# A change to a kernel

A Trainium2 kernel in Tile for eight cores. Each change is traced through the code before it is run; then its result is given, and at the end why.

## The inputs

From the reference program:

~~~python
D_MODEL = 2048
BATCH = 1
SEQ = 256
DEPTH = 1
W_RWKV = D_MODEL // 4
HEAD_DIM_RWKV = 64
N_HEADS_RWKV = W_RWKV // HEAD_DIM_RWKV
LORA_DECAY = 64
LORA_ICLR = 64
LORA_VRES = 32
LORA_GATE = 128
RWKV_GN_EPS = 64e-5
W_GDN = D_MODEL // 4
HEAD_DIM_GDN = 128
N_HEADS_GDN = W_GDN // HEAD_DIM_GDN
CONV_WIDTH = 4
GDN_CHUNK = 64
W_DIFF = D_MODEL // 2
HEAD_DIM_DIFF = 64
N_HEADS_DIFF = W_DIFF // (2 * HEAD_DIM_DIFF)
Q_BLOCK = 128
RWKV_COLS = 3 * W_RWKV + LORA_DECAY + LORA_ICLR + LORA_GATE
GDN_COLS = 4 * W_GDN + 2 * N_HEADS_GDN
DIFF_COLS = 3 * W_DIFF
N_IN = RWKV_COLS + GDN_COLS + DIFF_COLS
MIX_WIDTH = W_RWKV + W_GDN + W_DIFF
FFN_HIDDEN = -(-8 * D_MODEL // (3 * 256)) * 256
NORM_EPS = 1e-6
kernel_name = "hybrid_rwkv7_gdn_diffattn_block"
_first_inputs = setup_float32
_narrow_inputs = setup_float32
~~~

The reference program's inputs, by name, type and shape, before any split over the cores:

~~~text
x: bfloat16 [1, 256, 2048]
attn_norm_w: bfloat16 [1, 2048]
w_in: bfloat16 [1, 2048, 6920]
w_vres_a: bfloat16 [0, 2048, 32]
mu_rwkv: bfloat16 [1, 1792]
mu_vres: bfloat16 [0, 32]
rwkv_w0: bfloat16 [1, 512]
rwkv_w_lora_b: bfloat16 [1, 64, 512]
rwkv_a0: bfloat16 [1, 512]
rwkv_a_lora_b: bfloat16 [1, 64, 512]
rwkv_g_lora_b: bfloat16 [1, 128, 512]
rwkv_v0: bfloat16 [0, 512]
rwkv_v_lora_b: bfloat16 [0, 32, 512]
rwkv_k_k: bfloat16 [1, 512]
rwkv_k_a: bfloat16 [1, 512]
rwkv_r_k: bfloat16 [1, 8, 64]
rwkv_ln_w: bfloat16 [1, 512]
rwkv_ln_b: bfloat16 [1, 512]
gdn_conv_w: bfloat16 [1, 4, 1536]
gdn_A_log: bfloat16 [1, 4]
gdn_dt_bias: bfloat16 [1, 4]
gdn_norm_w: bfloat16 [1, 128]
diff_q_norm_w: bfloat16 [1, 64]
diff_k_norm_w: bfloat16 [1, 64]
diff_lambda_q1: bfloat16 [1, 64]
diff_lambda_k1: bfloat16 [1, 64]
diff_lambda_q2: bfloat16 [1, 64]
diff_lambda_k2: bfloat16 [1, 64]
diff_subln_w: bfloat16 [1, 128]
w_out: bfloat16 [1, 2048, 2048]
ffn_norm_w: bfloat16 [1, 2048]
w_ffn_in: bfloat16 [1, 2048, 11264]
w_ffn_out: bfloat16 [1, 5632, 2048]
~~~

## The kernel

This version passes the check below. Parts that the changes do not touch are left out, as marked.

~~~python
import math
import concourse.tile as tile
import concourse.bass as bass
from concourse import mybir
BF = mybir.dt.bfloat16
FH = mybir.dt.float16
F32 = mybir.dt.float32
AF = mybir.ActivationFunctionType
ALU = mybir.AluOpType
AX = mybir.AxisListType
G8 = [list(range(8))]
KAP = 0.5 * math.exp(-0.5)
NEG = -1.0e30
ET = mybir.EngineType
MS = {ET.Activation}
def input_shard_spec():
    M = ("core_a", "core_b", "hbm")
    return {"w_out": (None, None, M), "w_ffn_out": (None, None, M)}
class K:
    pass
def tri_solve(nc, k, S, L, LT, G, nm):
    mm = nc.tensor.matmul
    sh = [128, G, 128]
    v = nc.vector
    res = []
    def bc(m):
        return m[:].unsqueeze(1).to_broadcast(sh)
    def sq(name):
        return S(sh, BF, nm + name, tag=nm + "ts", bufs=10)
    def prod(a, b, name, add=None, eng=None):
        ps = k.P()
        for g in range(G):
            mm(ps[:, g * 128:(g + 1) * 128], lhsT=a[:, g, :], rhs=b[:, g, :], start=True, stop=True)
        o = sq(name)
        pv = ps[:, 0:G * 128].rearrange("p (g t) -> p g t", g=G)
        if add is not None:
            v.tensor_tensor(out=o[:], in0=pv, in1=add[:], op=ALU.add)
        elif eng == "v":
            v.tensor_copy(out=o[:], in_=pv)
        else:
            nc.scalar.copy(out=o[:], in_=pv)
        return o
    D = sq("D"); DT = sq("DT")
    v.tensor_tensor(out=D[:], in0=L, in1=bc(k.bd[16]), op=ALU.mult)
    v.tensor_tensor(out=DT[:], in0=LT, in1=bc(k.bd[16]), op=ALU.mult)
    Lo = {}
    for b in (16, 32, 64):
        Lo[b] = S(sh, BF, nm + f"L{b}")
        nc.gpsimd.tensor_tensor(out=Lo[b][:], in0=L, in1=bc(k.lo[b]), op=ALU.mult)
    D2 = prod(DT, D, "D2"); D2T = prod(D, DT, "D2T", eng="v")
    T = sq("T1"); TT = sq("T1T")
    v.tensor_tensor(out=T[:], in0=D[:], in1=bc(k.identb), op=ALU.add)
    v.tensor_tensor(out=TT[:], in0=DT[:], in1=bc(k.identb), op=ALU.add)
    yield res
    for i in (4, 8):
        nD = prod(D2T, D2, f"D{i}"); nDT = prod(D2, D2T, f"D{i}T")
        nT = prod(D2T, T, f"T{i}", add=T); nTT = prod(D2, TT, f"TT{i}", add=TT)
        D2, D2T, T, TT = nD, nDT, nT, nTT
        yield res
    nT = prod(D2T, T, "T16", add=T); nTT = prod(D2, TT, "TT16", add=TT)
    T, TT = nT, nTT
    yield res
    for b in (16, 32, 64):
        A1 = prod(Lo[b], TT, f"A{b}")
        yield res
        nTT = prod(T, A1, f"M{b}T", add=TT)
        if b < 64:
            T = prod(A1, T, f"M{b}", add=T)
        TT = nTT
        if b < 64:
            yield res
    res.append(TT)
    yield res
def step(g):
    try:
        return next(g)
    except StopIteration:
        return None
def kernel(tc, ins, outs):
    nc = tc.nc
    mm = nc.tensor.matmul
    tabs = {"tanh": [], "tab": None}
    def act(**kw):
        i = nc.scalar.activation(**kw)
        dep = lambda x, y: tc.add_manual_dep(x.ins, y.ins.name, mybir.DependencyInfo(
            mybir.DependencyClass.NoSync, mybir.DependencyReason.DATA), reason="table order")
        if kw["func"] == AF.Tanh:
            tabs["tanh"].append(i)
        elif kw["func"] in (AF.Ln, AF.Exp) and tabs["tab"] is not None:
            dep(i, tabs["tab"])
        return i
    V = nc.vector
    sp = nc.sync.partition_id()
    pid = nc.partition_id()
    kind = sp // 4
    idx = sp % 4
    gp = nc.gpsimd.partition_id()
    gidx = gp % 4
    k = K()
    def snap(eng, e, mx):
        return eng.snap(e, min_val=0, max_val=mx)
    from contextlib import ExitStack
    es = ExitStack()
    with es:
        pool = es.enter_context(tc.sbuf_pool(name="sb", bufs=1))
        pp = es.enter_context(tc.tile_pool(name="ps", bufs=8, space=bass.MemoryType.PSUM))
        def mk(p):
            def S(shape, dt, name, tag=None, bufs=None):
                return p.tile(shape, dt, name=name, tag=tag or name, bufs=bufs)
            return S
        S = mk(pool)
        def P(n=512):
            return pp.tile([128, 512], F32, name="pst", tag="ps")
        def PB(dt=BF):
            return pp.tile([128, 1024], dt, name="pstb", tag="ps")
        k.P = P
        def after(x, y):
            tc.add_manual_dep(x.ins, y.ins.name, mybir.DependencyInfo(mybir.DependencyClass.NoSync, mybir.DependencyReason.DATA), reason="order")
# ... lines 119 to 126 left out
        E = mk(epool)
        xes = ExitStack()
        XP = mk(xes.enter_context(tc.sbuf_pool(name="xp", bufs=1)))
# ... lines 130 to 136 left out
        win = ins["w_in"][0].rearrange("(ko p) n -> p ko n", p=128)
        wb = E([128, 3, 16, 128], BF, "wb")
        wd4 = E([128, 16, 256], BF, "wd4")
        wab = E([128, 16, 5], BF, "wab")
        wdf = E([128, 3, 16, 128], BF, "wdf")
        NA, NB_, NC_, ND = 7, 12, 5, 6
        prA = E([NA, 128], BF, "prA")
        prB = E([NB_, 128], BF, "prB")
        prC = E([NC_, 128], BF, "prC")
        prD = E([ND, 128], BF, "prD")
        scol = snap(nc.sync, idx * 128, 384)
        sd = bass.ds(scol, 128)
        gcol = snap(nc.gpsimd, gidx * 128, 384)
        gd = bass.ds(gcol, 128)
        def prow(eng, t, r, src):
            n = src.shape[0]
            eng.dma_start(out=t[r:r + n, 0:src.shape[1]], in_=src)
        A, SY, GP = nc.scalar, nc.sync, nc.gpsimd
        wlb = E([64, 128], BF, "wlb")
        alb = E([128, 128], BF, "alb")
        glb = E([128, 128], BF, "glb")
        adt = E([128, 2], BF, "adt")
        lqk = E([128, 4, 64], BF, "lqk")
        def win_blk(b, e):
            off = snap(nc.sync, e, 6920 - 128)
            SY.dma_start(out=wb[:, b], in_=win[:, :, bass.ds(off, 128)])
        prow(SY, prA, 3, ins["mu_rwkv"][0, 1536:1792].rearrange("(j c) -> j c", j=2))
        prow(SY, prD, 0, ins["gdn_norm_w"][0:1, :])
        prow(SY, prD, 1, ins["diff_subln_w"][0:1, :])
        off = snap(nc.sync, 1536 + kind * (idx * 128 + 256), 6920 - 256)
        SY.dma_start(out=wd4[:], in_=win[:, :, bass.ds(off, 256)])
        prow(SY, prA, 0, ins["mu_rwkv"][0, 0:1536].rearrange("(j c) -> j c", j=3)[:, sd])
        prow(SY, prA, 5, ins["rwkv_w0"][0:1, sd])
        prow(SY, prA, 6, ins["rwkv_a0"][0:1, sd])
        win_blk(0, 512 + kind * 1792 + idx * 128)
        SY.dma_start(out=wlb[:], in_=ins["rwkv_w_lora_b"][0][:, sd])
        SY.dma_start(out=alb[64:128], in_=ins["rwkv_a_lora_b"][0][:, sd])
        win_blk(1, kind * 2816 + idx * 128)
        for j in range(3):
            prow(SY, prB, 4 * j, ins["gdn_conv_w"][0, :, j * 512:(j + 1) * 512][:, sd])
        off = snap(nc.sync, idx + 3840, 6920 - 5)
        SY.dma_start(out=wab[:], in_=win[:, :, bass.ds(off, 5)])
        win_blk(2, 1024 + kind * 2304 + idx * 128)
        prow(SY, prC, 0, ins["rwkv_k_k"][0:1, sd])
        prow(SY, prC, 1, ins["rwkv_k_a"][0:1, sd])
        SY.dma_start(out=glb[:], in_=ins["rwkv_g_lora_b"][0][:, sd])
        for b in range(3):
            off = snap(nc.sync, sp * 128 + (3848 + b * 1024), 6920 - 128)
            SY.dma_start(out=wdf[:, b], in_=win[:, :, bass.ds(off, 128)])
        g1 = snap(nc.gpsimd, gidx * 1, 3)
        fcol = snap(nc.gpsimd, gp * 2, 14)
        class Late:
            def __init__(self, ref):
                self.ref = ref
            def dma_start(self, **kw):
                after(nc.gpsimd.dma_start(**kw), self.ref)
        def pool_loads(kd, ref):
            GP = Late(ref)
# ... lines 195 to 207 left out
        off = snap(nc.sync, sp * 256, 2048 - 256)
        nc.sync.dma_start(out=xsl[:], in_=ins["x"][0].rearrange("(a p) d -> p a d", p=128)[:, :, bass.ds(off, 256)])
        wfi_src = ins["w_ffn_in"][0].rearrange("(ko p) n -> p ko n", p=128)
        for base, n, dst in ((0, 704, 0), (5632 + 640, 64, 704), (5632, 640, 768)):
# ... lines 212 to 221 left out
        ones = S([128, 128], F32, "ones")
        onesb = S([128, 128], BF, "onesb")
        ident = S([128, 128], F32, "ident")
        asel = nc.gpsimd.affine_select
        k.identb = S([128, 128], BF, "identb")
        identb = k.identb
        identh = S([128, 128], FH, "identh")
        k.bd = {}
        k.lo = {}
        U0 = E([128, 128], BF, "U0")
        U1 = E([128, 128], BF, "U1")
        L0 = E([128, 128], BF, "L0")
        NM = E([128, 128], BF, "NM")
        blkm = E([128, 128], BF, "blkm")
        cen = E([128, 128], BF, "cen")
# ... lines 237 to 243 left out
        blk = k.bd[64]
        def consts(kd):
            k.dl = []
            D_ = k.dl.append
            V.memset(ones[:], 1.0)
            V.memset(onesb[:], 1.0)
            asel(out=ident[:], in_=ones[:], pattern=[[-1, 128]], compare_op=ALU.is_equal, fill=0.0, base=0, channel_multiplier=1)
            V.tensor_copy(out=identb[:], in_=ident[:])
            V.tensor_copy(out=identh[:], in_=ident[:])
            asel(out=U0[:], in_=onesb[:], pattern=[[1, 128]], compare_op=ALU.is_gt, fill=0.0, base=0, channel_multiplier=-1)
            asel(out=U1[:], in_=onesb[:], pattern=[[1, 128]], compare_op=ALU.is_ge, fill=0.0, base=0, channel_multiplier=-1)
            asel(out=L0[:], in_=onesb[:], pattern=[[-1, 128]], compare_op=ALU.is_gt, fill=0.0, base=0, channel_multiplier=1)
            D_(V.tensor_scalar(out=NM[:], in0=U0[:], scalar1=NEG, scalar2=None, op0=ALU.mult))
            for b in (16, 32, 64):
                t0, t1 = btm[b], k.bd[b]
                nb = 128 // b
# ... lines 260 to 263 left out
            for b in (16, 32, 64):
                l = k.lo[b]
                if b < 64:
                    D_(V.tensor_tensor(out=l[:], in0=k.bd[2 * b][:], in1=k.bd[b][:], op=ALU.subtract))
                else:
                    D_(V.tensor_tensor(out=l[:], in0=onesb[:], in1=k.bd[64][:], op=ALU.subtract))
                D_(V.tensor_tensor(out=l[:], in0=l[:], in1=L0[:], op=ALU.mult))
            D_(V.tensor_scalar(out=blkm[:], in0=blk[:], scalar1=1.0 / 64, scalar2=None, op0=ALU.mult))
            D_(V.tensor_tensor(out=cen[:], in0=identb[:], in1=blkm[:], op=ALU.subtract))
            D_(V.memset(onem[:], 1.0 / 128))
            V.memset(cst[:, 0:1], 1e-6)
            V.memset(cst[:, 1:2], 64e-5)
# ... lines 276 to 289 left out
        xT = E([128, 16, 256], FH, "xT")
        ss = E([128, 2, 3], F32, "ss")
        rstd = E([128, 2], F32, "rstd")
        def rms_col(out, s, n):
            nc.gpsimd.tensor_scalar(out=out, in0=s, scalar1=1.0 / n, scalar2=1e-6, op0=ALU.mult, op1=ALU.add)
            return nc.gpsimd.tensor_tensor(out=out, in0=out, in1=cst[:, 4:6], op=ALU.pow)
        def row_bc(col, out, Sx, nm):
            ps = P()
            for a in range(2):
                dg = Sx([128, 128], F32, f"{nm}{a}")
                V.tensor_scalar(out=dg[:], in0=ident[:], scalar1=col[:, a:a + 1], scalar2=None, op0=ALU.mult)
                mm(ps[:, a * 128:(a + 1) * 128], lhsT=ones[:], rhs=dg[:], start=True, stop=True)
            nc.scalar.copy(out=out, in_=ps[:, 0:256])
        def front(kd):
            consts(kd)
            fes = ExitStack()
            XQ = mk(fes.enter_context(tc.sbuf_pool(name="xq", bufs=1)))
# ... lines 307 to 309 left out
            def sqa(a, lo, hi, col):
                act(out=junk[:, 0:hi - lo], in_=xt[:, a, lo:hi], func=AF.Square, accum_out=ss[:, a, col:col + 1])
            def sqv(a, lo, hi, col):
                return V.scalar_tensor_tensor(out=junk2[:, 0:hi - lo], in0=xt[:, a, lo:hi], scalar=1.0, in1=xt[:, a, lo:hi],
                                              op0=ALU.mult, op1=ALU.mult, accum_out=ss[:, a, col:col + 1])
# ... lines 315 to 341 left out
        pvC = E([128, NC_], F32, "pvC")
        pvD = E([128, ND], F32, "pvD")
        def cols(dst, src, n):
            pb = PB()
            after(nc.tensor.transpose(pb[:, 0:n], src[:], identb[0:n, 0:n]), k.lt)
            V.tensor_copy(out=dst[:], in_=pb[:, 0:n])
        z0 = E([128, 5, 260], BF, "z0")
        def proj(ps, w):
            for ko in range(16):
                mm(ps, lhsT=w[:, ko, :], rhs=xT[:, ko, :], start=(ko == 0), stop=(ko == 15))
        def lnexp(out, in_, eps, Sx, nm, bias=0.0):
            l = Sx(list(out.shape), F32, nm, tag="ln", bufs=2)
            act(out=l[:], in_=in_, func=AF.Ln, bias=eps)
            act(out=out, in_=l[:], func=AF.Exp, scale=-0.5, bias=bias)
        def ln_tables():
            t = nc.scalar.preload_act_table_set("natural_log_exp_and_others")
            for i in tabs["tanh"]:
                after(t, i)
            tabs["tab"] = t
        def arm_start():
            tabs["tanh"] = []
            tabs["tab"] = None
        def diff(R):
            lam = R([128, 4], F32, "lam")
            qkw = R([128, 4], F32, "qkw")
            pqk = P()
            proj(pqk[:, 0:256], wdf[:, 0])
            yield
            proj(pqk[:, 256:512], wdf[:, 1])
            sqd = R([128, 512], BF, "sqd")
            act(out=sqd[:], in_=pqk[:], func=AF.Square)
            cols(pvD, prD, ND)
            V.tensor_scalar(out=qkw[:, 0:1], in0=pvD[:, 2:3], scalar1=0.125, scalar2=None, op0=ALU.mult)
            V.tensor_tensor(out=qkw[:, 1:2], in0=pvD[:, 3:4], in1=blk[:, 0:1], op=ALU.mult)
# ... lines 376 to 385 left out
            for a in range(2):
                for ko in range(16):
                    mm(psv[:, a * 128:(a + 1) * 128], lhsT=xT[:, ko, a * 128:(a + 1) * 128], rhs=wdf[:, 2, ko, :],
                       start=(ko == 0), stop=(ko == 15))
            nc.scalar.copy(out=dv[:].rearrange("p a t -> p (a t)"), in_=psv[:, 0:256])
            yield
            qn = R([128, 256], FH, "qn"); kn = R([128, 2, 256], FH, "kn")
            V.scalar_tensor_tensor(out=qn[:], in0=pqk[:, 0:256], scalar=qkw[:, 0:1], in1=rd[:, 0:256], op0=ALU.mult, op1=ALU.mult)
            for m in range(2):
                V.scalar_tensor_tensor(out=kn[:, m], in0=pqk[:, 256:512], scalar=qkw[:, 1 + m:2 + m], in1=rd[:, 256:512],
# ... lines 396 to 456 left out
        def rwkv():
# ... lines 458 to 460 left out
            R = mk(a_es.enter_context(tc.sbuf_pool(name="rw", bufs=1)))
# ... lines 462 to 467 left out
            pr = R([128, 5, 256], BF, "pr")
            def shift(b):
                V.tensor_tensor(out=dz[:, b], in0=z0[:, b, 3:259], in1=z0[:, b, 4:260], op=ALU.subtract)
                V.scalar_tensor_tensor(out=pr[:, b], in0=dz[:, b], scalar=pvA[:, b:b + 1], in1=z0[:, b, 4:260],
                                       op0=ALU.mult, op1=ALU.add)
            pl = P()
            proj(pl[:, 0:256], wd4[:, :, 0:128])
            nc.scalar.copy(out=z0[:, 3, 4:260], in_=pl[:, 0:256])
            shift(3)
            txw = R([64, 256], BF, "txw")
            act(out=txw[:], in_=pr[0:64, 3], func=AF.Tanh)
            pl2 = P()
            proj(pl2[:, 0:256], wd4[:, :, 128:256])
            nc.scalar.copy(out=z0[:, 4, 4:260], in_=pl2[:, 0:256])
            shift(4)
            sg = R([128, 256], BF, "sg")
            act(out=sg[:], in_=pr[:, 4], func=AF.Tanh, scale=0.5)
            V.tensor_scalar(out=sg[:], in0=sg[:], scalar1=0.5, scalar2=0.5, op0=ALU.mult, op1=ALU.add)
            pw = P(); pa = P(); pg = P()
            mm(pw[:, 0:256], lhsT=wlb[:], rhs=txw[:], start=True, stop=True)
            mm(pa[:, 0:256], lhsT=alb[64:128], rhs=pr[64:128, 3], start=True, stop=True)
            thw = R([128, 256], F32, "thw")
            act(out=thw[:], in_=pw[:, 0:256], func=AF.Tanh, scale=0.5, bias=hw0[:, 0:1])
# ... lines 491 to 496 left out
            V.tensor_tensor_scan(out=Ax[:, 1:257], data0=one256[:], data1=thw[:], initial=0.0, op0=ALU.add, op1=ALU.add)
            pkr = P()
            proj(pkr[:, 0:256], wb[:, 0])
            mm(pg[:, 0:256], lhsT=glb[:], rhs=sg[:], start=True, stop=True)
            rc = R([128, 5], F32, "rc")
            axr = Ax[:, 64:65 + 128].rearrange("p (a b) -> p a b", b=129)[:, 0, 0:129:128] if False else None
            for c in range(2):
                V.tensor_scalar(out=rc[:, c:c + 1], in0=Ax[:, 64 + 128 * c:65 + 128 * c], scalar1=KAP, scalar2=None, op0=ALU.mult)
# ... lines 505 to 519 left out
            kkr = R([128, 256], BF, "kkr")
            V.tensor_scalar(out=kkr[:], in0=pr[:, 1], scalar1=pvC[:, 0:1], scalar2=None, op0=ALU.mult)
            sqk = R([128, 256], BF, "sqk")
            V.tensor_tensor(out=sqk[:], in0=kkr[:], in1=kkr[:], op=ALU.mult)
            pkr2 = P()
            proj(pkr2[:, 0:256], wb[:, 1])
            pk = P()
            mm(pk[:, 0:256], lhsT=blk[:], rhs=sqk[:], start=True, stop=True)
            pvp = P()
            proj(pvp[:, 0:256], wb[:, 2])
            rin = R([128, 256], F32, "rin")
            lnexp(rin[:], pk[:, 0:256], epsc, R, "lnk")
            kf = R([128, 256], BF, "kf")
            V.tensor_scalar(out=kf[:], in0=tha[:], scalar1=hka[:, 0:1], scalar2=hka[:, 1:2], op0=ALU.mult, op1=ALU.add)
            V.tensor_tensor(out=kf[:], in0=kf[:], in1=pr[:, 1], op=ALU.mult)
            na = R([128, 256], BF, "na")
            V.tensor_scalar(out=na[:], in0=tha[:], scalar1=-0.5, scalar2=-0.5, op0=ALU.mult, op1=ALU.add)
            gg = R([128, 256], BF, "gg")
            nc.scalar.copy(out=gg[:], in_=pg[:, 0:256])
            ar = R([128, 2, 2, 128], BF, "ar")
            bt = R([128, 2, 128], BF, "bt"); kt = R([128, 2, 128], BF, "kt")
            kk = R([128, 256], BF, "kk")
            V.tensor_tensor(out=kk[:], in0=kkr[:], in1=rin[:], op=ALU.mult)
            V.tensor_tensor(out=ar[:, :, 0], in0=kk[:].rearrange(c2, c=2), in1=E1[:, :, 0:128], op=ALU.mult)
            V.tensor_tensor(out=na[:], in0=na[:], in1=kk[:], op=ALU.mult)
            V.tensor_tensor(out=bt[:], in0=na[:].rearrange(c2, c=2), in1=E2[:], op=ALU.mult)
            V.tensor_tensor(out=kt[:], in0=kf[:].rearrange(c2, c=2), in1=E2[:], op=ALU.mult)
            step(df)
            step(df)
            nc.scalar.copy(out=z0[:, 0, 4:260], in_=pkr2[:, 0:256])
            shift(0)
            V.tensor_tensor(out=ar[:, :, 1], in0=pr[:, 0].rearrange(c2, c=2), in1=E1[:, :, 1:129], op=ALU.mult)
            sh4 = [128, 2, 2, 128]
            LT = R(sh4, BF, "LT"); L = R(sh4, BF, "L")
            RB = R(sh4, BF, "RB"); WT = R(sh4, BF, "WT"); RK = R(sh4, BF, "RK")
            bcm = lambda m: m[:].unsqueeze(1).to_broadcast([128, 2, 128])
            p1s = []
            for h in range(2):
                hs = slice(64 * h, 64 * h + 64)
                p1 = P(); p3 = P()
                for c in range(2):
                    mm(p1[:, c * 256:(c + 1) * 256], lhsT=bt[hs, c], rhs=ar[hs, c], start=True, stop=True)
                    mm(p3[:, c * 128:(c + 1) * 128], lhsT=ar[hs, c, 0], rhs=bt[hs, c], start=True, stop=True)
                v1 = p1[:].rearrange("p (c w t) -> p c w t", c=2, w=2)
                p1s.append(v1)
                V.tensor_tensor(out=LT[:, :, h], in0=v1[:, :, 0], in1=bcm(U0), op=ALU.mult)
                V.tensor_tensor(out=L[:, :, h], in0=p3[:, 0:256].rearrange("p (c t) -> p c t", c=2), in1=bcm(L0), op=ALU.mult)
            g0 = tri_solve(nc, k, R, L[:, 0], LT[:, 0], 2, "s0")
            g1_ = tri_solve(nc, k, R, L[:, 1], LT[:, 1], 2, "s1")
            r0 = step(g0)
            r1 = step(g1_)
            step(df)
            nc.scalar.copy(out=z0[:, 2, 4:260], in_=pvp[:, 0:256])
            step(g0)
            shift(2)
            for h in range(2):
                V.tensor_tensor(out=RB[:, :, h], in0=p1s[h][:, :, 1], in1=bcm(U1), op=ALU.mult)
            step(g1_)
            rk = R([128, 256], BF, "rk")
            V.scalar_tensor_tensor(out=rk[:], in0=pr[:, 0], scalar=pvC[:, 2:3], in1=kf[:], op0=ALU.mult, op1=ALU.mult)
            pbn = P()
            mm(pbn[:, 0:256], lhsT=blk[:], rhs=rk[:], start=True, stop=True)
            vk = R([128, 4, 128], BF, "vk")
            pt = PB()
            for i, s in enumerate((pr[:, 2, 0:128], pr[:, 2, 128:256], kt[:, 0], bt[:, 0])):
                nc.tensor.transpose(pt[:, i * 128:(i + 1) * 128], s, identb[:])
            nc.scalar.copy(out=vk[:].rearrange("p a t -> p (a t)"), in_=pt[:, 0:512])
            step(g0)
            bg = R([128, 256], BF, "bg")
            V.tensor_tensor(out=bg[:], in0=pbn[:, 0:256], in1=pr[:, 2], op=ALU.mult)
            V.scalar_tensor_tensor(out=bg[:], in0=bg[:], scalar=pvC[:, 4:5], in1=gg[:], op0=ALU.add, op1=ALU.mult)
            step(g1_)
            for h in range(2):
                hs = slice(64 * h, 64 * h + 64)
                p2 = P()
                for c in range(2):
                    mm(p2[:, c * 256:(c + 1) * 256], lhsT=kt[hs, c], rhs=ar[hs, c], start=True, stop=True)
                v2 = p2[:].rearrange("p (c w t) -> p c w t", c=2, w=2)
                V.tensor_tensor(out=WT[:, :, h], in0=v2[:, :, 0], in1=bcm(U0), op=ALU.mult)
                V.tensor_tensor(out=RK[:, :, h], in0=v2[:, :, 1], in1=bcm(U1), op=ALU.mult)
                step(df)
                step(g0 if h == 0 else g1_)
            Rc = R([128, 2, 128], BF, "Rc"); X = R([128, 2, 128], BF, "X")
            S0 = R([128, 128], BF, "S0")
            def mmR(c, p):
                for h in range(2):
                    hs = slice(64 * h, 64 * h + 64)
                    mm(p[:, hs], lhsT=WT[:, c, h], rhs=vk[:, c, hs], start=True, stop=(c == 0))
                    if c == 1:
                        mm(p[:, hs], lhsT=ar[:, c, 0], rhs=S0[:, hs], start=False, stop=True)
                nc.scalar.copy(out=Rc[:, c], in_=p[:, 0:128])
            def mmX(c, TT):
                px = P()
                for h in range(2):
                    hs = slice(64 * h, 64 * h + 64)
                    mm(px[:, hs], lhsT=TT[:, h], rhs=Rc[:, c, hs], start=True, stop=True)
                V.tensor_copy(out=X[:, c], in_=px[:, 0:128])
            def mmY(c):
                py = P()
                for h in range(2):
                    hs = slice(64 * h, 64 * h + 64)
                    o = py[hs, 0:128]
                    mm(o, lhsT=vk[:, c, hs], rhs=RK[:, c, h], start=True, stop=False)
                    if c == 1:
                        mm(o, lhsT=S0[:, hs], rhs=ar[:, c, 1], start=False, stop=False)
                    mm(o, lhsT=X[:, c, hs], rhs=RB[:, c, h], start=False, stop=True)
                return py
            def gnorm(c, py):
                cs = slice(c * 128, (c + 1) * 128)
                y = R([128, 128], BF, f"y{c}")
                V.tensor_copy(out=y[:], in_=py[:, 0:128])
                pc = P()
                mm(pc[:, 0:128], lhsT=cen[:], rhs=y[:], start=True, stop=True)
                ys = R([128, 128], BF, f"ys{c}")
                act(out=ys[:], in_=pc[:, 0:128], func=AF.Square)
                tg = R([128, 128], F32, f"tg{c}")
                V.scalar_tensor_tensor(out=tg[:], in0=pc[:, 0:128], scalar=pvC[:, 3:4], in1=gg[:, cs], op0=ALU.mult, op1=ALU.mult)
                yield
                pvv = P()
                mm(pvv[:, 0:128], lhsT=blkm[:], rhs=ys[:], start=True, stop=True)
                rv = R([128, 128], F32, f"rv{c}")
                lnexp(rv[:], pvv[:, 0:128], cst[:, 1:2], R, f"lnv{c}")
                yield
                V.tensor_tensor(out=tg[:], in0=tg[:], in1=rv[:], op=ALU.mult)
                V.tensor_tensor(out=mix[:, 0, cs], in0=tg[:], in1=bg[:, cs], op=ALU.add)
            mmR(0, P())
            n = 0
            while not r0:
                step(g0)
                step(df)
                step(g1_)
            mmX(0, r0[0])
            step(df)
            p0 = P()
            mm(p0[:, 0:128], lhsT=vk[:, 2], rhs=vk[:, 0], start=True, stop=False)
            mm(p0[:, 0:128], lhsT=vk[:, 3], rhs=X[:, 0], start=False, stop=True)
            V.scalar_tensor_tensor(out=S0[:], in0=p0[:, 0:128], scalar=sref[:], in1=blk[:], op0=ALU.mult, op1=ALU.mult)
            while not r1:
                step(g1_)
                step(df)
            gn0 = gnorm(0, mmY(0))
            mmR(1, P())
            step(gn0)
# ... lines 663 to 665 left out
            gn1 = gnorm(1, py1)
            step(gn1)
            step(gn0)
            for _ in df:
                pass
            V.tensor_copy(out=pfn[:], in_=pvD[:, 4:6])
            step(gn1)
            step(gn1)
            a_es.close()
        def gdn():
# ... lines 676 to 678 left out
            R = mk(a_es.enter_context(tc.sbuf_pool(name="gd", bufs=1)))
# ... lines 680 to 700 left out
            def conv(j):
                pc = pcs[j // 2][:, (j % 2) * 256:(j % 2) * 256 + 256]
                for w in range(4):
                    mm(pc, lhsT=dw[:, j * 4 + w], rhs=z0[:, j, 1 + w:257 + w], start=(w == 0), stop=(w == 3))
# ... lines 705 to 730 left out
            GC = R([128, 2, 128], F32, "GC")
# ... lines 732 to 740 left out
            def silu_(out, x, nm):
                t = R([128, 256], F32, "sl" + nm, tag="sl", bufs=2)
                V.tensor_scalar(out=t[:], in0=x, scalar1=-1.0, scalar2=None, op0=ALU.mult)
                V.tensor_tensor(out=t[:], in0=t[:], in1=x, op=ALU.min)
                act(out=t[:], in_=t[:], func=AF.Exp)
                act(out=t[:], in_=t[:], func=AF.Ln, bias=cst[:, 3:4])
                V.scalar_tensor_tensor(out=t[:], in0=x, scalar=0.0, in1=t[:], op0=ALU.min, op1=ALU.subtract)
                act(out=t[:], in_=t[:], func=AF.Exp)
                V.tensor_tensor(out=out, in0=t[:], in1=x, op=ALU.mult)
# ... lines 750 to 767 left out
            V.tensor_tensor(out=kq[:, :, 0], in0=x2[:, 1].rearrange(c2, c=2), in1=rq[:, 256:512].rearrange(c2, c=2), op=ALU.mult)
            V.scalar_tensor_tensor(out=kq[:, :, 1], in0=x2[:, 0].rearrange(c2, c=2), scalar=128 ** -0.5,
                                   in1=rq[:, 0:256].rearrange(c2, c=2), op0=ALU.mult, op1=ALU.mult)
            m1 = R([128, 2, 128], BF, "m1"); m2 = R([128, 2, 128], BF, "m2")
            bcm = lambda m: m[:].unsqueeze(1).to_broadcast([128, 2, 128])
            V.scalar_tensor_tensor(out=m1[:].rearrange("p c t -> p (c t)"), in0=beta[:], scalar=-1.0, in1=dm[:].rearrange("p c t -> p (c t)"),
                                   op0=ALU.mult, op1=ALU.mult)
            V.tensor_tensor(out=m1[:], in0=m1[:], in1=bcm(U0), op=ALU.mult)
            pkk = P()
            for c in range(2):
                mm(pkk[:, c * 256:(c + 1) * 256], lhsT=kq[:, c, 0], rhs=kq[:, c].rearrange("p w t -> p (w t)"), start=True, stop=True)
            vv = pkk[:].rearrange("p (c w t) -> p c w t", c=2, w=2)
            LT = R([128, 2, 128], BF, "LT"); AT = R([128, 2, 128], BF, "AT"); L = R([128, 2, 128], BF, "L")
# ... lines 781 to 877 left out
        F = mk(lpool)
# ... lines 879 to 884 left out
        V.tensor_copy(out=xr[:].rearrange("p a t -> p (a t)"), in_=pb[:, 0:512])
        def send_(cc, i, dst, src, rep):
            inc = cc.remote_dma_broadcast_einops(dst, src, remote_sem=cc.sems[i], repeat=rep)
            cc.wait_inc(cc.sems[i], inc, acquire=[dst])
        with tc.collective(replica_groups=G8, shared_outs=[mixAll[:]], sems=2) as cc:
            for s_ in (1, 0):
# ... lines 891 to 915 left out
        V.tensor_copy(out=xs[:, 512:514], in_=pss[:, 0:2])
        V.tensor_tensor(out=xs[:, 514:516], in0=pss[:, 0:2], in1=xs[:, 512:514], op=ALU.subtract)
# ... lines 918 to 920 left out
        NB = 6
# ... lines 922 to 943 left out
        V.tensor_copy(out=x2t[:].rearrange("p a t -> p (a t)"), in_=pxt[:])
# ... lines 945 to 947 left out
        V.tensor_reduce(out=ssA[:], in_=xsA[1][:, :, 256:260].rearrange("p r a -> p a r"), axis=AX.X, op=ALU.add)
        V.tensor_tensor(out=ssA[:, 0:2], in0=ssA[:, 0:2], in1=ssA[:, 2:4], op=ALU.add)
# ... lines 950 to 972 left out
        def ffn_out(i, tok):
            for b in order[2 * i:2 * i + 2]:
                n = 128 if b < 5 else 64
                for c in range(8):
                    for a in tok:
                        mm(pf[a][:, 0:256], lhsT=actA[i][0:n, c, slot[b] % 2, a * 128:(a + 1) * 128], rhs=wfo[0:n, c, b, :],
                           start=(slot[b] == 0 and c == 0), stop=(slot[b] == 5 and c == 7))
        def send(i):
            send_(cc, 2 + i, actA[i][:], am[:, 2 * i:2 * i + 2], "R p a f -> S p R a f")
# ... lines 982 to 1003 left out
~~~

## The check

Each version is built for the chip and then run in the instruction-level simulator with its race detector on. The run must end, and the outputs must be finite and agree with the reference within bounds. A version can fail by a data race, a semaphore race, a deadlock, NaN or inf, wrong values, a read of memory that it has not written, or a refusal by the build. The simulator fills memory that was never written with NaN and refuses most reads of bytes that still belong to an earlier tile. Tile gives a tile its slot at its first write; tiles of one tag take their slots in the order in which the code first writes them, while other ready work may be reordered; a deadlock over slots is found when the kernel is built.

## Change 1, to the kernel above

~~~diff
--- before.py
+++ after.py
@@ -160,25 +160,25 @@
         def win_blk(b, e):
             off = snap(nc.sync, e, 6920 - 128)
             SY.dma_start(out=wb[:, b], in_=win[:, :, bass.ds(off, 128)])
-        prow(SY, prA, 3, ins["mu_rwkv"][0, 1536:1792].rearrange("(j c) -> j c", j=2))
-        prow(SY, prD, 0, ins["gdn_norm_w"][0:1, :])
-        prow(SY, prD, 1, ins["diff_subln_w"][0:1, :])
+        for j in range(3):
+            prow(SY, prB, 4 * j, ins["gdn_conv_w"][0, :, j * 512:(j + 1) * 512][:, sd])
         off = snap(nc.sync, 1536 + kind * (idx * 128 + 256), 6920 - 256)
         SY.dma_start(out=wd4[:], in_=win[:, :, bass.ds(off, 256)])
+        prow(SY, prA, 3, ins["mu_rwkv"][0, 1536:1792].rearrange("(j c) -> j c", j=2))
+        off = snap(nc.sync, idx + 3840, 6920 - 5)
+        SY.dma_start(out=wab[:], in_=win[:, :, bass.ds(off, 5)])
         prow(SY, prA, 0, ins["mu_rwkv"][0, 0:1536].rearrange("(j c) -> j c", j=3)[:, sd])
         prow(SY, prA, 5, ins["rwkv_w0"][0:1, sd])
         prow(SY, prA, 6, ins["rwkv_a0"][0:1, sd])
         win_blk(0, 512 + kind * 1792 + idx * 128)
         SY.dma_start(out=wlb[:], in_=ins["rwkv_w_lora_b"][0][:, sd])
         SY.dma_start(out=alb[64:128], in_=ins["rwkv_a_lora_b"][0][:, sd])
-        win_blk(1, kind * 2816 + idx * 128)
-        for j in range(3):
-            prow(SY, prB, 4 * j, ins["gdn_conv_w"][0, :, j * 512:(j + 1) * 512][:, sd])
-        off = snap(nc.sync, idx + 3840, 6920 - 5)
-        SY.dma_start(out=wab[:], in_=win[:, :, bass.ds(off, 5)])
-        win_blk(2, 1024 + kind * 2304 + idx * 128)
         prow(SY, prC, 0, ins["rwkv_k_k"][0:1, sd])
         prow(SY, prC, 1, ins["rwkv_k_a"][0:1, sd])
+        win_blk(1, kind * 2816 + idx * 128)
+        prow(SY, prD, 0, ins["gdn_norm_w"][0:1, :])
+        prow(SY, prD, 1, ins["diff_subln_w"][0:1, :])
+        win_blk(2, 1024 + kind * 2304 + idx * 128)
         SY.dma_start(out=glb[:], in_=ins["rwkv_g_lora_b"][0][:, sd])
         for b in range(3):
             off = snap(nc.sync, sp * 128 + (3848 + b * 1024), 6920 - 128)
@@ -349,6 +349,11 @@
         def proj(ps, w):
             for ko in range(16):
                 mm(ps, lhsT=w[:, ko, :], rhs=xT[:, ko, :], start=(ko == 0), stop=(ko == 15))
+        def projg(ps, w):
+            for ko in range(16):
+                mm(ps, lhsT=w[:, ko, :], rhs=xT[:, ko, :], start=(ko == 0), stop=(ko == 15))
+                if ko % 4 == 3:
+                    yield
         def lnexp(out, in_, eps, Sx, nm, bias=0.0):
             l = Sx(list(out.shape), F32, nm, tag="ln", bufs=2)
             act(out=l[:], in_=in_, func=AF.Ln, bias=eps)
@@ -365,9 +370,8 @@
             lam = R([128, 4], F32, "lam")
             qkw = R([128, 4], F32, "qkw")
             pqk = P()
-            proj(pqk[:, 0:256], wdf[:, 0])
-            yield
-            proj(pqk[:, 256:512], wdf[:, 1])
+            yield from projg(pqk[:, 0:256], wdf[:, 0])
+            yield from projg(pqk[:, 256:512], wdf[:, 1])
             sqd = R([128, 512], BF, "sqd")
             act(out=sqd[:], in_=pqk[:], func=AF.Square)
             cols(pvD, prD, ND)
@@ -387,6 +391,8 @@
                 for ko in range(16):
                     mm(psv[:, a * 128:(a + 1) * 128], lhsT=xT[:, ko, a * 128:(a + 1) * 128], rhs=wdf[:, 2, ko, :],
                        start=(ko == 0), stop=(ko == 15))
+                    if ko % 8 == 7:
+                        yield
             nc.scalar.copy(out=dv[:].rearrange("p a t -> p (a t)"), in_=psv[:, 0:256])
             yield
             qn = R([128, 256], FH, "qn"); kn = R([128, 2, 256], FH, "kn")
@@ -476,14 +482,7 @@
             shift(3)
             txw = R([64, 256], BF, "txw")
             act(out=txw[:], in_=pr[0:64, 3], func=AF.Tanh)
-            pl2 = P()
-            proj(pl2[:, 0:256], wd4[:, :, 128:256])
-            nc.scalar.copy(out=z0[:, 4, 4:260], in_=pl2[:, 0:256])
-            shift(4)
-            sg = R([128, 256], BF, "sg")
-            act(out=sg[:], in_=pr[:, 4], func=AF.Tanh, scale=0.5)
-            V.tensor_scalar(out=sg[:], in0=sg[:], scalar1=0.5, scalar2=0.5, op0=ALU.mult, op1=ALU.add)
-            pw = P(); pa = P(); pg = P()
+            pw = P(); pa = P()
             mm(pw[:, 0:256], lhsT=wlb[:], rhs=txw[:], start=True, stop=True)
             mm(pa[:, 0:256], lhsT=alb[64:128], rhs=pr[64:128, 3], start=True, stop=True)
             thw = R([128, 256], F32, "thw")
@@ -497,7 +496,6 @@
             V.tensor_tensor_scan(out=Ax[:, 1:257], data0=one256[:], data1=thw[:], initial=0.0, op0=ALU.add, op1=ALU.add)
             pkr = P()
             proj(pkr[:, 0:256], wb[:, 0])
-            mm(pg[:, 0:256], lhsT=glb[:], rhs=sg[:], start=True, stop=True)
             rc = R([128, 5], F32, "rc")
             axr = Ax[:, 64:65 + 128].rearrange("p (a b) -> p a b", b=129)[:, 0, 0:129:128] if False else None
             for c in range(2):
@@ -521,12 +519,8 @@
             V.tensor_scalar(out=kkr[:], in0=pr[:, 1], scalar1=pvC[:, 0:1], scalar2=None, op0=ALU.mult)
             sqk = R([128, 256], BF, "sqk")
             V.tensor_tensor(out=sqk[:], in0=kkr[:], in1=kkr[:], op=ALU.mult)
-            pkr2 = P()
-            proj(pkr2[:, 0:256], wb[:, 1])
             pk = P()
             mm(pk[:, 0:256], lhsT=blk[:], rhs=sqk[:], start=True, stop=True)
-            pvp = P()
-            proj(pvp[:, 0:256], wb[:, 2])
             rin = R([128, 256], F32, "rin")
             lnexp(rin[:], pk[:, 0:256], epsc, R, "lnk")
             kf = R([128, 256], BF, "kf")
@@ -534,71 +528,104 @@
             V.tensor_tensor(out=kf[:], in0=kf[:], in1=pr[:, 1], op=ALU.mult)
             na = R([128, 256], BF, "na")
             V.tensor_scalar(out=na[:], in0=tha[:], scalar1=-0.5, scalar2=-0.5, op0=ALU.mult, op1=ALU.add)
-            gg = R([128, 256], BF, "gg")
-            nc.scalar.copy(out=gg[:], in_=pg[:, 0:256])
             ar = R([128, 2, 2, 128], BF, "ar")
-            bt = R([128, 2, 128], BF, "bt"); kt = R([128, 2, 128], BF, "kt")
+            bt = R([128, 2, 128], BF, "bt")
             kk = R([128, 256], BF, "kk")
             V.tensor_tensor(out=kk[:], in0=kkr[:], in1=rin[:], op=ALU.mult)
             V.tensor_tensor(out=ar[:, :, 0], in0=kk[:].rearrange(c2, c=2), in1=E1[:, :, 0:128], op=ALU.mult)
             V.tensor_tensor(out=na[:], in0=na[:], in1=kk[:], op=ALU.mult)
             V.tensor_tensor(out=bt[:], in0=na[:].rearrange(c2, c=2), in1=E2[:], op=ALU.mult)
-            V.tensor_tensor(out=kt[:], in0=kf[:].rearrange(c2, c=2), in1=E2[:], op=ALU.mult)
-            step(df)
-            step(df)
-            nc.scalar.copy(out=z0[:, 0, 4:260], in_=pkr2[:, 0:256])
-            shift(0)
-            V.tensor_tensor(out=ar[:, :, 1], in0=pr[:, 0].rearrange(c2, c=2), in1=E1[:, :, 1:129], op=ALU.mult)
             sh4 = [128, 2, 2, 128]
             LT = R(sh4, BF, "LT"); L = R(sh4, BF, "L")
             RB = R(sh4, BF, "RB"); WT = R(sh4, BF, "WT"); RK = R(sh4, BF, "RK")
             bcm = lambda m: m[:].unsqueeze(1).to_broadcast([128, 2, 128])
-            p1s = []
-            for h in range(2):
-                hs = slice(64 * h, 64 * h + 64)
-                p1 = P(); p3 = P()
+            def pair(c, a, b, dst, m):
+                p = P()
+                for h in range(2):
+                    hs = slice(64 * h, 64 * h + 64)
+                    mm(p[:, h * 128:(h + 1) * 128], lhsT=a[hs], rhs=b[hs], start=True, stop=True)
+                V.tensor_tensor(out=dst[:, c], in0=p[:, 0:256].rearrange("p (h t) -> p h t", h=2), in1=bcm(m), op=ALU.mult)
+            g_ = []
+            for c in range(2):
+                pair(c, bt[:, c], ar[:, c, 0], LT, U0)
+                pair(c, ar[:, c, 0], bt[:, c], L, L0)
+                g_.append(tri_solve(nc, k, R, L[:, c], LT[:, c], 2, f"s{c}"))
+            g0, g1_ = g_
+            rk = R([128, 256], BF, "rk")
+            vk = R([128, 4, 128], BF, "vk")
+            bg = R([128, 256], BF, "bg")
+            sg = R([128, 256], BF, "sg")
+            gg = R([128, 256], BF, "gg")
+            kt = R([128, 2, 128], BF, "kt")
+            def rest():
+                V.tensor_tensor(out=kt[:], in0=kf[:].rearrange(c2, c=2), in1=E2[:], op=ALU.mult)
+                pr_ = P()
+                yield from projg(pr_[:, 0:256], wb[:, 1])
+                nc.scalar.copy(out=z0[:, 0, 4:260], in_=pr_[:, 0:256])
                 for c in range(2):
-                    mm(p1[:, c * 256:(c + 1) * 256], lhsT=bt[hs, c], rhs=ar[hs, c], start=True, stop=True)
-                    mm(p3[:, c * 128:(c + 1) * 128], lhsT=ar[hs, c, 0], rhs=bt[hs, c], start=True, stop=True)
-                v1 = p1[:].rearrange("p (c w t) -> p c w t", c=2, w=2)
-                p1s.append(v1)
-                V.tensor_tensor(out=LT[:, :, h], in0=v1[:, :, 0], in1=bcm(U0), op=ALU.mult)
-                V.tensor_tensor(out=L[:, :, h], in0=p3[:, 0:256].rearrange("p (c t) -> p c t", c=2), in1=bcm(L0), op=ALU.mult)
-            g0 = tri_solve(nc, k, R, L[:, 0], LT[:, 0], 2, "s0")
-            g1_ = tri_solve(nc, k, R, L[:, 1], LT[:, 1], 2, "s1")
+                    pair(c, kt[:, c], ar[:, c, 0], WT, U0)
+                    yield
+                shift(0)
+                V.tensor_tensor(out=ar[:, :, 1], in0=pr[:, 0].rearrange(c2, c=2), in1=E1[:, :, 1:129], op=ALU.mult)
+                pv_ = P()
+                yield from projg(pv_[:, 0:256], wb[:, 2])
+                nc.scalar.copy(out=z0[:, 2, 4:260], in_=pv_[:, 0:256])
+                shift(2)
+                for c in range(2):
+                    pair(c, bt[:, c], ar[:, c, 1], RB, U1)
+                    yield
+                    pair(c, kt[:, c], ar[:, c, 1], RK, U1)
+                    yield
+                pt = PB()
+                for i, s in enumerate((pr[:, 2, 0:128], pr[:, 2, 128:256], kt[:, 0], bt[:, 0])):
+                    nc.tensor.transpose(pt[:, i * 128:(i + 1) * 128], s, identb[:])
+                nc.scalar.copy(out=vk[:].rearrange("p a t -> p (a t)"), in_=pt[:, 0:512])
+                yield
+                pl2 = P()
+                yield from projg(pl2[:, 0:256], wd4[:, :, 128:256])
+                nc.scalar.copy(out=z0[:, 4, 4:260], in_=pl2[:, 0:256])
+                shift(4)
+                se = R([128, 256], F32, "se")
+                V.tensor_scalar(out=se[:], in0=pr[:, 4], scalar1=-1.0, scalar2=80.0, op0=ALU.mult, op1=ALU.min)
+                act(out=se[:], in_=se[:], func=AF.Exp)
+                yield
+                V.tensor_scalar(out=se[:], in0=se[:], scalar1=1.0, scalar2=None, op0=ALU.add)
+                with nc.allow_low_precision("gate"):
+                    V.reciprocal(out=sg[:], in_=se[:])
+                pg = P()
+                mm(pg[:, 0:256], lhsT=glb[:], rhs=sg[:], start=True, stop=True)
+                nc.scalar.copy(out=gg[:], in_=pg[:, 0:256])
+                yield
+                V.scalar_tensor_tensor(out=rk[:], in0=pr[:, 0], scalar=pvC[:, 2:3], in1=kf[:], op0=ALU.mult, op1=ALU.mult)
+                pbn = P()
+                mm(pbn[:, 0:256], lhsT=blk[:], rhs=rk[:], start=True, stop=True)
+                V.tensor_tensor(out=bg[:], in0=pbn[:, 0:256], in1=pr[:, 2], op=ALU.mult)
+                V.scalar_tensor_tensor(out=bg[:], in0=bg[:], scalar=pvC[:, 4:5], in1=gg[:], op0=ALU.add, op1=ALU.mult)
+                yield
+            def rest_diff():
+                rg = rest()
+                for _ in range(11):
+                    step(rg)
+                    yield
+                while True:
+                    a = next(df, 0)
+                    b = next(rg, 0)
+                    if a == 0 and b == 0:
+                        return
+                    yield
+            fl = rest_diff()
             r0 = step(g0)
             r1 = step(g1_)
-            step(df)
-            nc.scalar.copy(out=z0[:, 2, 4:260], in_=pvp[:, 0:256])
-            step(g0)
-            shift(2)
-            for h in range(2):
-                V.tensor_tensor(out=RB[:, :, h], in0=p1s[h][:, :, 1], in1=bcm(U1), op=ALU.mult)
-            step(g1_)
-            rk = R([128, 256], BF, "rk")
-            V.scalar_tensor_tensor(out=rk[:], in0=pr[:, 0], scalar=pvC[:, 2:3], in1=kf[:], op0=ALU.mult, op1=ALU.mult)
-            pbn = P()
-            mm(pbn[:, 0:256], lhsT=blk[:], rhs=rk[:], start=True, stop=True)
-            vk = R([128, 4, 128], BF, "vk")
-            pt = PB()
-            for i, s in enumerate((pr[:, 2, 0:128], pr[:, 2, 128:256], kt[:, 0], bt[:, 0])):
-                nc.tensor.transpose(pt[:, i * 128:(i + 1) * 128], s, identb[:])
-            nc.scalar.copy(out=vk[:].rearrange("p a t -> p (a t)"), in_=pt[:, 0:512])
-            step(g0)
-            bg = R([128, 256], BF, "bg")
-            V.tensor_tensor(out=bg[:], in0=pbn[:, 0:256], in1=pr[:, 2], op=ALU.mult)
-            V.scalar_tensor_tensor(out=bg[:], in0=bg[:], scalar=pvC[:, 4:5], in1=gg[:], op0=ALU.add, op1=ALU.mult)
-            step(g1_)
-            for h in range(2):
-                hs = slice(64 * h, 64 * h + 64)
-                p2 = P()
-                for c in range(2):
-                    mm(p2[:, c * 256:(c + 1) * 256], lhsT=kt[hs, c], rhs=ar[hs, c], start=True, stop=True)
-                v2 = p2[:].rearrange("p (c w t) -> p c w t", c=2, w=2)
-                V.tensor_tensor(out=WT[:, :, h], in0=v2[:, :, 0], in1=bcm(U0), op=ALU.mult)
-                V.tensor_tensor(out=RK[:, :, h], in0=v2[:, :, 1], in1=bcm(U1), op=ALU.mult)
-                step(df)
-                step(g0 if h == 0 else g1_)
+            n = 0
+            while not r1:
+                step(g0)
+                step(fl)
+                step(g1_)
+                step(fl)
+            while not r0:
+                step(g0)
+            for _ in range(0):
+                pass
             Rc = R([128, 2, 128], BF, "Rc"); X = R([128, 2, 128], BF, "X")
             S0 = R([128, 128], BF, "S0")
             def mmR(c, p):
@@ -643,20 +670,12 @@
                 V.tensor_tensor(out=tg[:], in0=tg[:], in1=rv[:], op=ALU.mult)
                 V.tensor_tensor(out=mix[:, 0, cs], in0=tg[:], in1=bg[:, cs], op=ALU.add)
             mmR(0, P())
-            n = 0
-            while not r0:
-                step(g0)
-                step(df)
-                step(g1_)
             mmX(0, r0[0])
-            step(df)
+            step(fl)
             p0 = P()
             mm(p0[:, 0:128], lhsT=vk[:, 2], rhs=vk[:, 0], start=True, stop=False)
             mm(p0[:, 0:128], lhsT=vk[:, 3], rhs=X[:, 0], start=False, stop=True)
             V.scalar_tensor_tensor(out=S0[:], in0=p0[:, 0:128], scalar=sref[:], in1=blk[:], op0=ALU.mult, op1=ALU.mult)
-            while not r1:
-                step(g1_)
-                step(df)
             gn0 = gnorm(0, mmY(0))
             mmR(1, P())
             step(gn0)
@@ -666,7 +685,7 @@
             gn1 = gnorm(1, py1)
             step(gn1)
             step(gn0)
-            for _ in df:
+            for _ in fl:
                 pass
             V.tensor_copy(out=pfn[:], in_=pvD[:, 4:6])
             step(gn1)
~~~

### Trace

1. The diff, hunk by hunk.
 - Loads: sync-queue DMAs into `prB`, `wab`, `prA`, `prC`, `prD` and `wb` are reordered; destinations and sources are unchanged.
 - `projg`: `proj` with a yield after every fourth `ko`.
 - `diff`: `pqk` is filled through `projg`, and the `psv` loop gains yields.
 - `rwkv` start: the `pl2`, `sg` and `pg` work is removed, as are the early `pkr2`, `pvp` and `gg` copies.
 - Middle: `pair(c, a, b, dst, m)` replaces the per-head `p1`/`p3`/`p2`. `rest()` now makes `kt`, z0[0], `WT`, ar[:, :, 1], z0[2], `RB`, `RK`, `vk`, z0[4], `sg`, `gg`, `rk` and `bg`. `rest_diff()` merges it with `df`, and one loop drives the solvers and `fl`.
 - Tail: the solver loops after `mmR` and `mmX` go, one `step(fl)` stays before `p0`, and the drain is over `fl`.

2. Loads. Each `off` is snapped directly before its use, `sd` is made earlier, and every destination is a whole tile or the same rows as before. `prA` rows 3..4, 0..2, 5 and 6 remain disjoint. Only arrival times move, and Tile places the waits. Closed.

3. Are the solver inputs complete? `pair(c, bt[:, c], ar[:, c, 0], LT, U0)` writes LT[:, c], shape [128, 2, 128], head h from columns h*128. The removed code filled LT[:, :, h] and passed LT[:, 0], the same [chunk, head] layout. `L` has its operands swapped and mask `L0`, as before. Both are written before either solver's first step.

4. `pair` on the PE. For h=0 the operands sit on partitions 0..63, for h=1 on 64..127, so these are two row tiles with K=64, and both write `p`, one bank, all four quadrants, in columns 0..127 and 128..255. The removed code gave each head its own `p1`, `p3` and `p2`. Can the two writes overlap? The Trainium skill's PSUM page says that two TensorE writes from different row tiles of one tiling mode into one bank and quadrant raise PSUM_COLLISION, and its tensor-engine page says that matmuls on different row groups run concurrently. Queue order alone therefore does not keep them apart, and no instruction of another engine stands between them. This is a real hazard on the chip. Whether the two overlap depends on timing, and the checker reports it only if it follows row tiles within one queue. It stays open as a candidate for B.

5. New gate arithmetic. `se = min(-x, 80)`, then Exp gives at most about 5.5e34, finite in fp32; adding 1 and taking the reciprocal gives a small bf16 value, never inf. A large negative argument gives exp near 0 and a gate of 1. This equals 0.5*tanh(x/2)+0.5 apart from the clamp. The bf16 reciprocal stands inside `allow_low_precision`. Exp runs in the table set that the nearby Ln/Exp calls use. Nothing fails here.

6. Trips of the solver loop. The yields of `tri_solve` are: after T1 (1), i=4 and 8 (2, 3), T16 (4), b=16 (5, 6), b=32 (7, 8), b=64 after A1 (9), and after `res.append(TT)` (10). `r1 = step(g1_)` takes the first. `while not r1` needs nine more, so it runs nine trips. Each trip calls `step(fl)` twice: 18 `fl` steps. `g0` also reaches its tenth yield in trip nine, before `g1_`, so `while not r0` runs zero trips.

7. How far does `rest` get per `fl` step? For steps 1..11 `rest_diff` does one `step(rg)` and yields. From step 12 each takes `next(df, 0)` and `next(rg, 0)`; a bare yield returns None, which is not equal to 0, so the loop goes on. Thus `fl` step n is `rest` step n, however many yields the partly omitted `diff` has.

8. The steps of `rest`:
 - 1..4: `kt`, then `projg` on wb[:, 1] (ko 0..3 up to 12..15).
 - 5, 6: z0[0] copy, WT c=0, then WT c=1.
 - 7..10: shift(0), ar[:, :, 1], `projg` on wb[:, 2].
 - 11..14: z0[2] copy and shift(2), RB c=0; RK c=0; RB c=1; RK c=1.
 - 15: the transposes and `vk`.
 - 16..19: `projg` on wd4[:, :, 128:256] into `pl2`; step 19 yields right after ko=15.
 - 20: z0[4] copy, shift(4), `se`, Exp.
 - 21: `sg`, `pg`, and `nc.scalar.copy(out=gg[:], in_=pg[:, 0:256])`.
 - 22: `rk`, `pbn`, `bg`.

9. Readers after the loop, with 18 steps done. `mmR(0, P())` reads `WT` (steps 5, 6) and `vk` (15): written. `mmX(0, r0[0])` reads `Rc` and the solution: written. The one `step(fl)` makes 19. `p0` reads `vk` and `X`, and gives `S0`. `mmY(0)` reads `vk`, RK c=0 (12), X and RB c=0 (11): written. `mmR(1, P())` reads ar[:, 1, 0] and `S0`: written.

10. Next is `step(gn0)`, the first step of `gnorm(0, ...)`. It executes `V.scalar_tensor_tensor(out=tg[:], in0=pc[:, 0:128], scalar=pvC[:, 3:4], in1=gg[:, cs], ...)`. Who has written `gg` by then? Its only writer is `rest` step 21, and 19 have been issued. Nothing between `step(fl)` and `step(gn0)` advances `fl`; the omitted lines 663 to 665 stand after `step(gn0)`, so they cannot help. The removed code copied `gg` from `pg` well before the solvers, and that copy is gone.

11. Can scheduling repair this? Tile draws its dependencies from the order in which the code issues accesses. The read comes first, so the later copy into `gg` is ordered after the read as a write-after-read, never before it. No earlier write of the name `gg` exists in the changed function; the tile is created just before `rest` by `gg = R([128, 256], BF, "gg")`, and that call writes nothing. The read meets bytes that hold no `gg` data on every schedule. It closes as a fault.

12. Remaining places. `bg` is written at step 22 and is read by the third step of `gn0`; whether that falls before the drain depends on lines 663 to 665, which are left out. `gn1`'s first step reads gg[:, 128:256], also before the drain, so unless those lines advance `fl` twice it repeats the fault. PSUM slots: `prod` and `pair` take and free one bank per call, while `pl2`, `pqk` and `py` are the long holders among the printed lines, so eight banks show no cycle. The banks that `diff` holds in its omitted lines cannot be counted.

13. Weighing. Two faults stand. Step 4 is met earlier in time but depends on overlap of two in-order matmuls and on the checker following row tiles. Step 10 follows from counting alone and holds on every schedule: 19 steps taken against 21 needed. The forecast is a read of `gg` before anything has written it; the bank conflict of `pair` is the main alternative, and NaN in `tg` would be the same fault seen one instruction later.

Verdict before the run: it reads memory that it has not written, or goes out of bounds (chance of passing: 4 in 100).

### Result

The version failed with a data race.

~~~text
concourse.bass_interp.WorkerRaceCondition: Worker process crashed during simulation: 1 (exit code 1), 2 (exit code 1), 3 (exit code 1), 4 (exit code 1)
Worker 1 raised bass_rust.PsumBankConflict: PSUM bank conflict (core 0): PE WRITE(pst_496) and the earlier PE WRITE(pst_496) both use PSUM bank 7, partitions 0-31, and nothing orders them: the earlier instruction is PE instruction #222 and engine PE is only synchronized with PE instructions through #220. PSUM collision: two Tensor Engine matmuls from different row tiles (stationary operands at SBUF partitions 0 and 64, tiling mode 64x128) write the same PSUM bank quadrant (partitions 0-127 and 0-127) without ordering. The PE array runs different row tiles of one tiling mode concurrently; on tr [cut]
Prior Instruction I-497 :  PE Matmult out=[dt.float32@pst_496_set:[[512, 128], [1, 128]]] in=[dt.bfloat16@ar_484_set:[[512, 64], [1, 128]], dt.bfloat16@bt_485_set:[[256, 64], [1, 128]]] start_tensor_calc=True stop_tensor_calc=True tile_size=(64, 128) tile_position=(0, 0) ldweights=False  layer=timed_kernel
Current Instruction I-498 :  PE Matmult out=[dt.float32@pst_496_set+128:[[512, 128], [1, 128]]] in=[dt.bfloat16@ar_484_set+32768:[[512, 64], [1, 128]], dt.bfloat16@bt_485_set+16384:[[256, 64], [1, 128]]] start_tensor_calc=True stop_tensor_calc=True tile_size=(64, 128) tile_position=(64, 0) ldweights=False  update:S[PE_88]+=2 layer=timed_kernel
Prior Instruction Traceback:
File "kernel.py", line 890, in kernel
rwkv()
File "kernel.py", line 550, in rwkv
pair(c, bt[:, c], ar[:, c, 0], LT, U0)
File "kernel.py", line 546, in pair
mm(p[:, h * 128:(h + 1) * 128], lhsT=a[hs], rhs=b[hs], start=True, stop=True)
~~~

## Trying a fix

Step 4 found it: I-497 (`tile_position=(0, 0)`) and I-498 (`tile_position=(64, 0)`) write `pst_496`, bank 7, unordered, in `pair`. Each head needs its own bank. Step 10's unwritten `gg` is mended too: `fl` must reach 22 before `gn0`, for `gg` and `bg`.

~~~diff
--- before.py
+++ after.py
@@ -541,9 +541,9 @@
             bcm = lambda m: m[:].unsqueeze(1).to_broadcast([128, 2, 128])
             def pair(c, a, b, dst, m):
-                p = P()
                 for h in range(2):
                     hs = slice(64 * h, 64 * h + 64)
-                    mm(p[:, h * 128:(h + 1) * 128], lhsT=a[hs], rhs=b[hs], start=True, stop=True)
-                V.tensor_tensor(out=dst[:, c], in0=p[:, 0:256].rearrange("p (h t) -> p h t", h=2), in1=bcm(m), op=ALU.mult)
+                    p = P()
+                    mm(p[:, 0:128], lhsT=a[hs], rhs=b[hs], start=True, stop=True)
+                    V.tensor_tensor(out=dst[:, c, h], in0=p[:, 0:128], in1=m[:], op=ALU.mult)
             g_ = []
             for c in range(2):
@@ -672,5 +672,6 @@
             mmR(0, P())
             mmX(0, r0[0])
-            step(fl)
+            for _ in range(4):
+                step(fl)
             p0 = P()
             mm(p0[:, 0:128], lhsT=vk[:, 2], rhs=vk[:, 0], start=True, stop=False)
~~~

Two live PSUM tiles never share a bank, so the row tiles of `pair` part; each is freed by its own multiply. The solver loop gives 18 `fl` steps and four more make 22, so `gg` and `bg` precede `gnorm`. The risk is in the left-out lines: `diff` now yields more often, and `gdn` may read `pvD` before `diff` writes it. Eight banks look enough. A pass is likely. Chance of passing: 77 in 100.

The patched version passed the check.

The run confirms that the two hunks together pass; neither was tested alone, and the patched version was not run on a chip. The patch cures both faults, at the price of two multiplies per `pair` call instead of one and of four `fl` steps bunched before `p0`. The try says that `fl` must reach 22 "before `gn0`": its first step needs only 21, for `gg`; `bg` is read in its third. The `pvD` risk was a guess at left-out lines.

## Why change 1 failed

The rule that decides is in the Trainium skill's PSUM page: different row tiles must not write one bank and quadrant at the same time, and disjoint columns do not help. The page reports error 1004 at 4 or more fp32 columns; here each matmul writes 128. A chip is therefore harmed too. Before the change each head took its own `p1`, `p3` and `p2`.

The second fault has its own rule: Tile orders accesses as the code issues them, so a later write never serves an earlier read. Before the change `gg` was copied ahead of the solvers.

The trace in hindsight. Step 4 found the cause but left it open, saying the checker reports it "only if it follows row tiles within one queue" and that overlap "depends on timing". The check reports accesses that nothing orders, so overlap need not be shown. Step 4 had already established that queue order does not separate row tiles and that no instruction of another engine stands between the two matmuls.

Step 13 then ranked that pair below step 10 as merely possible. No wait orders its two matmuls, and the `LT` pair is issued before any solver step, far ahead of `gnorm`.

The counts of steps 6 to 10 hold: 18 + 1 = 19 steps of `rest` against the 21 that `gg` needs. That second fault is real in the code, but the first run stopped before reaching it. The patched version takes 18 + 4 = 22 before `gn0`, enough for all of `rest`.

Step 12's "eight banks show no cycle" rested on an incomplete count: `pr_`, `pv_` and `psv` are also held across yields. The build, which finds slot deadlocks, did go through.

To carry over. When matmuls of different row tiles, such as two heads with K=64 at partitions 0 and 64, are merged into one PSUM tile, check that no two row tiles of one tiling mode write the same bank and quadrant without a wait or an explicit drain: column offsets and queue order do not separate them.
